# A change to a kernel

A Trainium2 kernel in raw Bass. Each change is traced through the code before it is run; then its result is given, and at the end why.

## The inputs

From the reference program:

~~~python
D_MODEL = 1024
BATCH = 1
SEQ = 512
DEPTH = 1
CHUNK = 64
D_MIX = D_MODEL
D_POOL = D_MIX // 2
D_LRU = D_MIX - D_POOL
POOL_WINDOWS = (2, 4, 8, 16)
POOL_GROUPS = len(POOL_WINDOWS)
POOL_GW = D_POOL // POOL_GROUPS
LRU_HEADS = 8
LRU_HD = D_LRU // LRU_HEADS
CONV_W = 4
LRU_C = 8.0
PEER_HEADS = 8
PEER_NKEYS = 128
PEER_N = PEER_NKEYS * PEER_NKEYS
PEER_DKEY = 256
PEER_TOPK = 16
PEER_BLOCK = 128
LN_EPS = 1e-5
ALPHA = (2.0 * DEPTH) ** 0.25
BETA = (8.0 * DEPTH) ** -0.25
kernel_name = "hybrid_pool_rglru_peer_deepnorm_adaln"
_drawn_inputs = setup_inputs
def setup_inputs(seed: int = 0) -> dict:
    key = jax.random.key(seed)
    ks = jax.random.split(key, 32)
    f32 = jnp.float32
    D = D_MODEL
    L = DEPTH
    def nrm(k, shape, s):
        return jax.random.normal(k, shape, f32) * s
    gate_slots = jnp.repeat(jnp.array([0.0, 0.0, 1.0, 0.0, 0.0, 1.0], f32), D)
    a_c = jax.random.uniform(ks[15], (L, D_LRU), f32, 0.9, 0.999)
    a0 = a_c ** (1.0 / LRU_C)
    return {
        "x": nrm(ks[0], (BATCH, SEQ, D), 1.0),
        "c": nrm(ks[1], (BATCH, D), 1.0),
        "ln0_g": 1.0 + nrm(ks[2], (D,), 0.02),
        "ln0_b": nrm(ks[3], (D,), 0.02),
        "ada_w": nrm(ks[4], (L, D, 6 * D), 0.2 * D ** -0.5),
        "ada_b": gate_slots + nrm(ks[5], (L, 6 * D), 0.02),
        "w_in": nrm(ks[6], (L, D, D_POOL + 2 * D_LRU), D ** -0.5),
        "pool_w": nrm(ks[7], (L, POOL_GROUPS, POOL_GW, POOL_GW), POOL_GW ** -0.5),
        "pool_scale": 1.0 + nrm(ks[8], (L, D_POOL), 0.02),
        "conv_w": nrm(ks[9], (L, CONV_W, 1, D_LRU), CONV_W ** -0.5),
        "conv_b": nrm(ks[10], (L, D_LRU), 0.02),
        "lru_wa": nrm(ks[11], (L, LRU_HEADS, LRU_HD, LRU_HD), LRU_HD ** -0.5),
        "lru_ba": nrm(ks[12], (L, LRU_HEADS, LRU_HD), 0.02),
        "lru_wx": nrm(ks[13], (L, LRU_HEADS, LRU_HD, LRU_HD), LRU_HD ** -0.5),
        "lru_bx": nrm(ks[14], (L, LRU_HEADS, LRU_HD), 0.02),
        "lru_lambda": jnp.log(a0) - jnp.log1p(-a0),
        "w_out": nrm(ks[16], (L, D_MIX, D), BETA * D_MIX ** -0.5),
        "ln1_g": 1.0 + nrm(ks[17], (L, D), 0.02),
        "ln1_b": nrm(ks[18], (L, D), 0.02),
        "peer_wq": nrm(ks[19], (L, D, PEER_HEADS * PEER_DKEY), D ** -0.5),
        "peer_k1": nrm(ks[20], (L, PEER_NKEYS, PEER_DKEY // 2), (PEER_DKEY // 2) ** -0.5),
        "peer_k2": nrm(ks[21], (L, PEER_NKEYS, PEER_DKEY // 2), (PEER_DKEY // 2) ** -0.5),
        "peer_u": nrm(ks[22], (L, PEER_N, D), D ** -0.5),
        "peer_v": nrm(ks[23], (L, PEER_N, D), BETA),
        "ln2_g": 1.0 + nrm(ks[24], (L, D), 0.02),
        "ln2_b": nrm(ks[25], (L, D), 0.02),
    }
def setup_inputs(seed=0):
    import zlib
    import numpy as np
    out = dict(_drawn_inputs(seed))
    spreads = {}
    factors = {'lru_ba': 19.445, 'lru_bx': 5.725, 'ln2_g': 8.167, 'ln2_b': 8.021, 'pool_scale': 2.791}
    for name, (base, spread) in spreads.items():
        noise = np.random.default_rng([zlib.crc32(name.encode()), seed]).standard_normal(out[name].shape)
        drawn = base * np.exp(spread * noise) if base else spread * noise
        out[name] = __import__('jax').numpy.asarray(drawn.astype(out[name].dtype))
    for name, factor in factors.items():
        out[name] = (out[name] * factor).astype(out[name].dtype)
    return out
~~~

## The kernel

This version passes the check below. Parts that the changes do not touch are left out, as marked.

~~~python
from contextlib import ExitStack
import concourse.bass as bass
from concourse import mybir
from concourse.alu_op_type import AluOpType as ALU
F32 = mybir.dt.float32
F32R = mybir.dt.float32r
F16 = mybir.dt.float16
U32 = mybir.dt.uint32
ACT = mybir.ActivationFunctionType
AX = mybir.AxisListType
P = 128
D = 1024
KD = D // P
S = 512
TB = S // P
NMOD = 6
WINDOWS = (2, 4, 8, 16)
NG = len(WINDOWS)
CONV_W = 4
H = 8
DK = 256
NK = 128
K = 16
PICKS = H * K
CHUNK_C = 512
PIECES = ([("ada", j) for j in range(4)] + [("win", 1), ("ada", 4), ("ada", 5), ("win", 0), ("ada", 6), ("ada", 7)]
          + [("win", 2), ("ada", 8), ("ada", 9), ("wout", 0), ("wout", 1), ("ada", 10)]
          + [("wq", 0), ("ada", 11), ("wq", 1), ("wq", 2), ("wq", 3)])
GATE_PIECES = (4, 5, 10, 11)
SLOTS = 4
SLOT_OF = [n % SLOTS for n in range(len(PIECES) - 5)] + [0, 3, 1, 2, 3]
CAND_A = 4 * K
CAND = CAND_A + (K - 4) * 4
LN_EPS = 1e-5
ALPHA = 2.0 ** 0.25
LRU_C = 8.0
DROPPED = -3.0e38
PAD_P = max(WINDOWS)
PAD_C = 4
NT = NK
GT = 2
RT = 2 * GT
OUTS = 2 * TB
TOK = 8
STAGE_T = 64
NST = S // STAGE_T
T_TURN, T_RANK, T_SCATTER, T_STORE = 22, 24, 4 * TB, 8
T_EARLY = T_RANK + T_SCATTER + T_STORE
GATE_UP = 2.0 ** 15
COLS = {}
# ... lines 51 to 56 left out
NCOLS = _n
ROWS = ("ln0_g", "ln0_b", "ln1_g", "ln1_b", "ln2_g", "ln2_b", "gate1_b", "gate2_b")
FIN_POOL = 2
Y_BANKS = 6
BANKS_RANK = (7, 1)
BANKS_SCATTER = (7, 6)
AT_SCORES = (6, 12)
AT_EXP = 20
C_ID, C_IOTA, C_ONE, C_MEAN, C_EPS, C_CNT = 0, P, 2 * P, 3 * P, 3 * P + 1, 3 * P + 2
NCONST = C_CNT + NG * PAD_P
class Chain:
    def __init__(self, eng, sem, reg=None, per=0):
        self.eng, self.sem, self.reg, self.per, self.n = eng, sem, reg, per, 0
    def link(self, ins):
        ins.then_inc(self.sem, 1)
        self.n += 1
        self.eng.wait_ge(self.sem, self.n if self.reg is None else self.reg * self.per + self.n)
def build(nc, x, cols, rows, consts, ada_w, w_in, w_out, wq, pool_w, wa, wx, k1t, k2t, ut, v, out):
    ctx = ExitStack()
    with ctx:
        def sb(name, shape, dt=F32):
            return ctx.enter_context(nc.sbuf_tensor(name, shape, dt))
        def sem(name):
            return ctx.enter_context(nc.semaphore(name))
        gates = nc.dram_tensor("gates_dram", [NT // 2, P, NST, 2 * STAGE_T], F32, kind="Internal").ap()
        early = nc.dram_tensor("early_dram", [T_EARLY, P, S], F32, kind="Internal").ap()
        bank = [ctx.enter_context(nc.psum_tensor(f"bank{i}", [P, 512], F32)) for i in range(8)]
# ... lines 84 to 97 left out
        hsum = sb("hsum", [P, H, KD])
        hmean = sb("hmean", [P, H, KD])
        before = ExitStack()
        ARENA = 23552
        hT = before.enter_context(nc.sbuf_tensor("hT", [P, KD, S], F32))
        wbuf = before.enter_context(nc.sbuf_tensor("wbuf", [P, SLOTS * KD * CHUNK_C], F32))
        arena = before.enter_context(nc.sbuf_tensor("arena", [P, ARENA], F32))
        before.close()
        h_hi = sb("h_hi", [P, KD, S], F32R)
# ... lines 107 to 124 left out
        def vec(name, j=None):
            a, b = COLS[name]
            return col[:, a:b] if j is None else col[:, a + j:a + j + 1]
        silu_c = sc[:, 0:8]
        scale1, bias1, scale2, bias2 = (sc[:, 8 * n:8 * n + 8] for n in (1, 2, 3, 4))
# ... lines 130 to 132 left out
        h2T = wbuf[:, 3 * KD * CHUNK_C:].rearrange("p (k n) -> p k n", k=KD)
        piece_buf = wbuf[:, :].rearrange("p (s k n) -> p s k n", s=SLOTS, k=KD)
# ... lines 135 to 187 left out
                "decay_ready", "a_ready", "tanh_ready", "b_square_ready", "b_root_ready", "gated_x_ready",
                "gelu_ready", "lru_ready", "mod_part_ready", "gate_bias_landed", "gate_rows_ready", "y_summed", "y_read",
                "residual_scaled", "residual_ready"))
        (s_hmean, s_centre, s_qmm, s_qev, s_smm, s_sev, s_routed, s_eq, s_eqmul, s_e1e2, s_qsd,
         s_shift, s_exp, s_wt, s_hot, s_scmm, s_scev) = (
            sem(n) for n in (
                "head_mean_ready", "wq_centred", "q_summed", "q_ready", "scores_summed", "scores_ready",
                "scores_ranked", "match_ready", "match_times_index", "experts_ready",
                "q_sd_ready", "values_shifted", "exp_ready", "weights_ready",
                "onehots_ready", "scatter_bank_full", "scatter_bank_read"))
        s_hhi, s_hlo, s_uhi, s_ulo, s_vhi, s_vlo, s_whi, s_wlo, s_keyof = (
            sem(n) for n in ("h_hi_ready", "h_lo_ready", "u_hi_ready", "u_lo_ready", "v_hi_ready", "v_lo_ready",
                             "weighted_hi_ready", "weighted_lo_ready", "key_table_ready"))
# ... lines 201 to 208 left out
        s_cv, s_cl, s_cs, s_cf, s_ff = (sem(n) for n in ("vector_step", "route_step", "softmax_step",
                                                   "final_step", "final_stats"))
        src = {"ada": ada_w, "win": w_in, "wout": w_out, "wq": wq}
        at_piece = {p: n for n, p in enumerate(PIECES)}
        ada_order = [j for name, j in PIECES if name == "ada"]
        win_order = [j for name, j in PIECES if name == "win"]
        def piece(name, j):
            return piece_buf[:, SLOT_OF[at_piece[(name, j)]]]
        def wait_piece(eng, name, j):
            n = at_piece[(name, j)]
            eng.wait_ge(s_piece[SLOT_OF[n]], 16 * SLOT_OF[:n + 1].count(SLOT_OF[n]))
        def used_up(n):
            name, j = PIECES[n]
            if name == "ada":
                return s_part, ada_order.index(j) + 1
            if name == "win":
                return s_zmm, 4 * (win_order.index(j) + 1)
            if name == "wout":
                return s_ymm, 2 * TB
            return s_centre, 2 * (j + 1)
        def query_weights(h, half):
            at = (h % 2) * DK + half * P
            return piece("wq", h // 2)[:, :, at:at + P]
        def both_of(tables, at):
            return tables[:, :, bass.ds(at, TOK)].unsqueeze(2).to_broadcast([P, 2, P, TOK])
        def of(table, at):
            return table[:, bass.ds(at, TOK)].unsqueeze(1).to_broadcast([P, P, TOK])
# ... lines 236 to 247 left out
            def load_u(i, c):
                tile = i * RT + (c + RT)
                sp.wait_ge(s_ulo, i * RT + (c + 1))
                sp.dma_start(u_raw[:, c % RT:c % RT + 1], ut[bass.ds(tile, 1)]
                             .rearrange("a p k n -> p a k n")).then_inc(s_u[c % RT], 16)
            def store_early(i, c):
                tile = i * RT + c
                sp.wait_ge(s_act, i * RT + (c + 1))
                sp.dma_start(early[bass.ds(tile, 1)].rearrange("a p n -> p a n"),
                             gelu_out[:, c % GT:c % GT + 1, :]).then_inc(s_spill[c % GT], 16)
# ... lines 258 to 320 left out
        def _(pool):
            def load_rows(g, b):
                for row, name in ((row_g, g), (row_b, b)):
                    r = ROWS.index(name)
                    pool.dma_start(row[:, :], rows[r:r + 1, :].to_broadcast([P, D])).then_inc(s_rows, 16)
            def load_gate_bias(name):
                r = ROWS.index(name)
                pool.dma_start(row_gate[:, :], rows[r:r + 1, :].to_broadcast([P, D])).then_inc(s_gatein, 16)
# ... lines 329 to 335 left out
            pool.dma_start(pw, pool_w.rearrange("g i j -> i g j")).then_inc(s_gatew, 16)
            def affine(nth, n):
                if n == 0:
                    pool.wait_ge(s_tr, KD * (nth + 1))
                    pool.wait_ge(s_rows, 32 * (nth + 1))
                tb = n % TB
                if n < TB:
                    pool.tensor_tensor(xt[:, tb, :], xt[:, tb, :], row_g[:, :], ALU.mult).then_inc(s_x0mul, 1)
                else:
                    pool.wait_ge(s_x0mul, TB * nth + tb + 1)
                    pool.tensor_tensor(xt[:, tb, :], xt[:, tb, :], row_b[:, :], ALU.add).then_inc(s_x0, 1)
            pool.wait_ge(s_piece[3], 16)
            load_rows("ln0_g", "ln0_b")
# ... lines 349 to 353 left out
            pool.wait_ge(s_sig, 8)
            for c in range(4):
                pool.tensor_tensor(gi[:, c, :], gi[:, c, :], xc[:, c, :], ALU.mult).then_inc(s_ix, 1)
            pool.wait_ge(s_ymm, 2 * TB)
            pool.wait_ge(s_yres, 2 * TB)
            load_gate_bias("gate2_b")
            def centre(h):
                pool.wait_ge(s_hmean, h + 1)
                w = piece("wq", h // 2)[:, :, (h % 2) * DK:(h % 2 + 1) * DK]
                pool.tensor_tensor(w, w, hmean[:, h, :].unsqueeze(2).to_broadcast([P, KD, DK]), ALU.add
                                   ).then_inc(s_centre, 1)
            def lo_wq(h):
                for half in range(2):
                    pool.wait_ge(s_qhi, 2 * h + half + 1)
                    pool.tensor_tensor(u_lo[:, half], query_weights(h, half), u_hi[:, half].bitcast(F32), ALU.subtract
                                       ).then_inc(s_qlo, 1)
            pool.dma_start(keys[:, 0, :], k1t).then_inc(s_keys, 16)
            pool.dma_start(keys[:, 1, :], k2t).then_inc(s_keys, 16)
            for a in range(4):
                centre(a)
                lo_wq(a)
            for h, ahead in enumerate(((), (4, 5), (6, 7), ())):
                for a in ahead:
                    centre(a)
                    lo_wq(a)
                pool.wait_ge(s_eq, h + 1)
                eb = eq_b.rearrange("p (t j) a -> p t j a", t=TB)
                pool.tensor_tensor(eb, eb, s_posf[:, 1].unsqueeze(2).to_broadcast([P, TB, K, K]),
                                   ALU.mult).then_inc(s_eqmul, 1)
            def split_u(i, c):
                pool.wait_ge(s_uhi, i * RT + (c + 1))
                pool.tensor_tensor(u_lo[:, c % GT], u_raw[:, c % RT], u_hi[:, c % GT].bitcast(F32), ALU.subtract
                                   ).then_inc(s_ulo, 1)
            def split_v(s, n):
                pool.wait_ge(s_vhi, n + 1)
                pool.tensor_tensor(v_lo[:, s, :], v_raw[:, s, :], v_hi[:, s, :].bitcast(F32), ALU.subtract
                                   ).then_inc(s_vlo, 1)
# ... lines 391 to 422 left out
            for tb in range(FIN_POOL):
                pool.wait_ge(s_fnorm, tb + 1)
                pool.tensor_tensor(xt[:, tb, :], xt[:, tb, :], row_g[:, :], ALU.mult).then_inc(s_fing, 1)
                pool.wait_ge(s_fing, tb + 1)
                pool.tensor_tensor(xt[:, tb, :], xt[:, tb, :], row_b[:, :], ALU.add).then_inc(s_fin[tb], 1)
        @block.scalar
        def _(act):
# ... lines 430 to 434 left out
            act.wait_ge(s_absl, 1)
            act.activation(t4[2], t4[0], ACT.Exp, scale=-1.0).then_inc(s_expl, 1)
            def root_of_variance(nth):
                for tb in range(TB):
                    act.wait_ge(s_aggr, TB * nth + tb + 1)
                    act.activation(sd[:, tb:tb + 1], mv[:, tb, 1:2], ACT.Sqrt, bias=eps).then_inc(s_sd, 1)
            def modulate(nth, banks, scale, bias):
                act.wait_ge(s_sc, nth + 1)
                for k in range(KD):
                    made = bank[banks[k % len(banks)]][:, :]
                    act.wait_ge(s_tr, KD * nth + k + 1)
                    if nth:
                        act.activation(h_hi[:, k, :], made, ACT.Identity, bias=bias[:, k:k + 1],
                                       scale=scale[:, k:k + 1]).then_inc(s_hhi, 1)
                    act.activation((hT, h2T)[nth][:, k, :], made, ACT.Identity, bias=bias[:, k:k + 1],
                                   scale=scale[:, k:k + 1]).then_inc(s_h, 1)
            root_of_variance(0)
            modulate(0, (2, 3, 4, 5), scale1, bias1)
            act.wait_ge(s_zero, 4)
            for n in range(12):
                dst = (zx[:, n % 4, PAD_C:], zp[:, n % 4, PAD_P:], zg[:, n % 4, :])[n // 4]
                act.wait_ge(s_zmm, n + 1)
                act.activation(dst, bank[n % 2][:, :], ACT.Copy).then_inc(s_zev, 1)
            act.wait_ge(s_zev, 12)
            for c in range(4):
                act.activation(zg[:, c, :], zg[:, c, :], ACT.Gelu_apprx_tanh).then_inc(s_gelu, 1)
            for n in range(8):
                c, dst, bias = n // 2, (gr, gi)[n % 2], ("lru_ba", "lru_bx")[n % 2]
                act.wait_ge(s_gmm, n + 1)
                act.activation(dst[:, c, :], bank[4 + n % 2][:, :], ACT.Sigmoid, bias=vec(bias, c)).then_inc(s_sig, 1)
            for g in range(NG):
                act.wait_ge(s_poolmm, g + 1)
# ... lines 467 to 470 left out
            for c in range(4):
                act.activation(pa[:, c, PAD_P:], gr[:, c, :], ACT.Exp, scale=decay[:, c:c + 1]).then_inc(s_a, 1)
            act.wait_ge(s_a, 4)
            for c in range(4):
                act.activation(gr[:, c, :], gr[:, c, :], ACT.Tanh, scale=ndecay[:, c:c + 1]).then_inc(s_th, 1)
            for c in range(4):
                act.wait_ge(s_bsq, c + 1)
                act.activation(pb[:, c, PAD_P:], pb[:, c, PAD_P:], ACT.Sqrt).then_inc(s_sqrt, 1)
            root_of_variance(1)
            act.wait_ge(s_part, len(ada_order))
            modulate(1, (4, 5), scale2, bias2)
            def hi_wq(h, half):
                act.wait_ge(s_centre, h + 1)
                if h:
                    act.wait_ge(s_qmm, 2 * h + half - 1)
                act.activation(u_hi[:, half], query_weights(h, half), ACT.Copy).then_inc(s_qhi, 1)
            def queries(i, par, h, first):
                if not first:
                    act.wait_ge(s_smm, h - 1)
                for half in range(2):
                    act.wait_ge(s_qmm, h * 2 + (half + 1))
                    act.activation(qT[:, par, half, :], bank[half][:, :], ACT.Copy)
                    act.activation(sq[:, par, half, :], bank[half][:, :], ACT.Square).then_inc(s_qev, 1)
                    if h + 1 < H:
                        hi_wq(h + 1, half)
            def scores(par, h, first):
                act.wait_ge(s_smm, h + 1)
                if not first:
                    act.wait_ge(s_routed, h - 1)
                for b in range(2):
                    act.activation(s_all[:, par, 2 * b:2 * b + 2, :],
                                   bank[(2, 5)[par] + b][:, :].rearrange("p (t n) -> p t n", t=2), ACT.Copy
                                   ).then_inc(s_sev, 1)
            def hi_u(i, c):
                act.wait_ge(s_u[c % RT], i * 16 + 16 * (c // RT + 1))
                if c >= GT or not isinstance(i, int):
                    act.wait_ge(s_amm, i * RT + (c - (GT - 1)))
                act.activation(u_hi[:, c % GT], u_raw[:, c % RT], ACT.Copy).then_inc(s_uhi, 1)
            def early_gelu(i, c, banks):
                act.wait_ge(s_amm, i * RT + (c + 1))
                if c >= GT or not isinstance(i, int):
                    act.wait_ge(s_spill[c % GT], i * 32 + 16 * (c // GT))
                act.activation(gelu_out[:, c % GT, :], bank[banks[c % GT]][:, :], ACT.Gelu_apprx_tanh
                               ).then_inc(s_act, 1)
                hi_u(i, c + GT)
            def rank_tiles(a, b):
                for n in range(a, b):
                    early_gelu(0, n, BANKS_RANK)
            act.wait_ge(s_ymm, 2 * TB)
            hi_wq(0, 0)
            hi_wq(0, 1)
            queries(0, 0, 0, True)
            queries(0, 1, 1, True)
            scores(0, 0, True)
# ... lines 525 to 534 left out
            scores(1, H - 1, False)
            act.activation(pk[:, 0, :], bank[4][:, 0:TB * H], ACT.Sqrt, bias=eps).then_inc(s_qsd, 1)
            rank_tiles(AT_SCORES[1], AT_EXP)
            act.wait_ge(s_shift, 1)
            act.activation(vs, wt, ACT.Exp).then_inc(s_exp, 1)
            rank_tiles(AT_EXP, T_TURN)
            for n, (dst, scale) in enumerate(((i1T, 1.0), (i2T, 1.0), (wT[:, 0:S // 2], GATE_UP), (wT[:, S // 2:], GATE_UP))):
                act.wait_ge(s_scmm, n + 1)
                src_at = slice(0, S) if n < 2 else slice((n - 2) * S // 2, (n - 1) * S // 2)
                act.activation(dst, bank[n][:, src_at], ACT.Copy, scale=scale).then_inc(s_scev, 1)
            for n in range(T_TURN, T_RANK):
                early_gelu(0, n, BANKS_SCATTER)
# ... lines 547 to 558 left out
            def hi_v(s, landed, free):
                act.wait_ge(s_v[s], landed)
                if free is not None:
                    act.wait_ge(s_vmm, free)
                act.activation(v_hi[:, s, :], v_raw[:, s, :], ACT.Copy).then_inc(s_vhi, 1)
# ... lines 564 to 569 left out
            def gelu(i, c, first):
                act.wait_ge(s_amm, i * RT + (c + 1))
                if first:
                    act.wait_ge(s_spill[c % GT], 16 * T_EARLY // GT)
                else:
                    act.wait_ge(s_w, i * RT + (c - (GT - 1)))
                act.activation(gelu_out[:, c % GT, :], bank[c % RT][:, :], ACT.Gelu_apprx_tanh).then_inc(s_act, 1)
# ... lines 577 to 600 left out
            for tb in range(TB):
                act.wait_ge(s_ff, tb + 1)
                act.activation(sd[:, tb:tb + 1], mv[:, tb, 1:2], ACT.Sqrt, bias=eps).then_inc(s_fsd, 1)
                act.wait_ge(s_frs, tb + 1)
                act.activation(xt[:, tb, :], xt[:, tb, :], ACT.Identity, bias=nmean[:, tb:tb + 1],
                               scale=rstd[:, tb:tb + 1]).then_inc(s_fnorm, 1)
        @block.tensor
        def _(pe):
            def modulation(j):
                n = ada_order.index(j)
                pe.wait_ge(s_part, n + 1)
                if j in GATE_PIECES:
                    mm = pe.matmul(bank[(6, 3)[j % 2]][:, :], ones, part[:, n % 2, :], start=True, stop=True)
                else:
                    for m in range(4):
                        mm = pe.matmul(bank[7][:, 4 * j + m:4 * j + m + 1], part[:, n % 2, m * P:(m + 1) * P],
                                       ones[:, 0:1], start=True, stop=True)
                mm.then_inc(s_modmm, 1)
            def transposes(nth, banks, chunks=range(KD)):
                pe.wait_ge(s_ln, TB * (nth + 1))
                for k in chunks:
                    if k >= len(banks):
                        pe.wait_ge(s_h, KD * nth + k - len(banks) + 1)
                    for tb in range(TB):
                        mm = pe.transpose(bank[banks[k % len(banks)]][:, tb * P:(tb + 1) * P],
                                          xt[:, tb, k * P:(k + 1) * P], ident)
                    mm.then_inc(s_tr, 1)
            pe.wait_ge(s_cst, 16)
            transposes(0, (2, 3, 4, 5), range(4))
            for j in range(4):
                modulation(j)
            transposes(0, (2, 3, 4, 5), range(4, KD))
            pe.wait_ge(s_h, KD)
            for n in range(12):
                wait_piece(pe, "win", win_order[n // 4])
# ... lines 636 to 664 left out
            def mixer_output(n, chunks):
                for k in chunks:
                    mm = pe.matmul(bank[n % Y_BANKS][:, :], yT[:, k, (n // 2) * P:(n // 2 + 1) * P],
                                   piece("wout", n % 2)[:, k, :], start=(k == 0), stop=(k == KD - 1))
                return mm
# ... lines 670 to 672 left out
            for n in range(2 * TB):
                if n >= Y_BANKS:
                    pe.wait_ge(s_yres, n - Y_BANKS + 1)
                mixer_output(n, range(NG if n < Y_BANKS else 0, KD)).then_inc(s_ymm, 1)
            transposes(1, (4, 5))
            pe.wait_ge(s_yres, 2 * TB)
            modulation(10)
            modulation(11)
            def thrice(out, k, n, pairs):
                (a_hi, a_lo), (b_hi, b_lo) = pairs
                pe.matmul(out, a_hi, b_hi, start=(k == 0), stop=False)
                pe.matmul(out, a_hi, b_lo, start=False, stop=False)
                return pe.matmul(out, a_lo, b_hi, start=False, stop=(k == n - 1))
            def queries(par, h, first):
                for half in range(2):
                    pe.wait_ge(s_qlo, 2 * h + half + 1)
                    if not first:
                        pe.wait_ge(s_qev, h * 2 + (half - 1))
                    for k in range(KD):
                        if first:
                            pe.wait_ge(s_hlo, k + 1)
                        mm = thrice(bank[half][:, :], k, KD, ((u_hi[:, half, k, :], u_lo[:, half, k, :]),
                                                              (h_hi[:, k, :], h_lo[:, k, :])))
                    mm.then_inc(s_qmm, 1)
            def scores(par, h, first, var_at):
                pe.wait_ge(s_qev, h * 2 + 2)
                if not first:
                    pe.wait_ge(s_sev, h * 2 - 2)
                for tb in range(TB):
                    for half in range(2):
                        at = (tb % 2) * DK + half * NK
                        pe.matmul(bank[(2, 5)[par] + tb // 2][:, at:at + NK],
                                  qT[:, par, half, tb * P:(tb + 1) * P], keys[:, half, :], start=True, stop=True)
                for tb in range(TB):
                    for half in range(2):
                        mm = pe.matmul(bank[4][:, var_at(tb)], sq[:, par, half, tb * P:(tb + 1) * P], mean_col,
                                       start=(half == 0), stop=(half == 1))
                mm.then_inc(s_smm, 1)
            def static_at(h):
                return lambda tb: slice(h * TB + tb, h * TB + tb + 1)
            def register_at(h):
                return lambda tb: bass.ds(h * TB + tb, 1)
            pe.wait_ge(s_h, 2 * KD)
            pe.wait_ge(s_yres, 2 * TB)
            queries(0, 0, True)
            queries(1, 1, False)
            pe.wait_ge(s_keys, 32)
# ... lines 720 to 730 left out
            def expert_inputs(i, c, b, free, chunks=range(KD)):
                if 0 in chunks:
                    pe.wait_ge(s_ulo, i * RT + (c + 1))
                    if free is not None:
                        pe.wait_ge(s_act, free)
                for k in chunks:
                    mm = thrice(bank[b][:, :], k, KD, ((u_hi[:, c % GT, k, :], u_lo[:, c % GT, k, :]),
                                                       (h_hi[:, k, :], h_lo[:, k, :])))
                if KD - 1 in chunks:
                    mm.then_inc(s_amm, 1)
# ... lines 741 to 783 left out
            def values(g2, o, n, first):
                t, d = slice(o // 2 * P, (o // 2 + 1) * P), slice(o % 2 * 512, (o % 2 + 1) * 512)
                if not first:
                    pe.wait_ge(s_acc, n - 3)
                for j in range(GT):
                    s = GT * g2 + j
                    mm = thrice(bank[4 + o % 4][:, :], j, GT, ((w_hi[:, s, t], w_lo[:, s, t]),
                                                               (v_hi[:, s, d], v_lo[:, s, d])))
                mm.then_inc(s_vmm, 1)
# ... lines 793 to 819 left out
        def _(ve):
            steps = Chain(ve, s_cv)
            link = steps.link
            def block_stats(tb):
                for b in range(2):
                    last = ve.bn_stats(st[:, tb, b, :], xt[:, tb, b * 512:(b + 1) * 512])
                link(last)
                ve.bn_aggr(mv[:, tb, :], st[:, tb, :, :]).then_inc(s_aggr, 1)
            def normalise(nth, tb):
                ve.wait_ge(s_sd, TB * nth + tb + 1)
                link(ve.reciprocal(rstd[:, tb:tb + 1], sd[:, tb:tb + 1]))
                ve.wait_ge(s_aggr, TB * nth + tb + 1)
                ve.tensor_scalar(xt[:, tb, :], xt[:, tb, :], mv[:, tb, 0:1], rstd[:, tb:tb + 1],
                                 ALU.subtract, ALU.mult).then_inc(s_ln, 1)
            def partial_modulation(j):
                n = ada_order.index(j)
                wait_piece(ve, "ada", j)
                if n >= 2:
                    ve.wait_ge(s_modmm, n - 1)
                for k in range(KD):
                    if k == 0:
                        link(ve.tensor_scalar(part[:, n % 2, :], piece("ada", j)[:, k, :], silu_c[:, k:k + 1],
                                              None, ALU.mult))
                        continue
                    last = ve.scalar_tensor_tensor(out=part[:, n % 2, :], in0=piece("ada", j)[:, k, :],
                                                   scalar=silu_c[:, k:k + 1], in1=part[:, n % 2, :],
                                                   op0=ALU.mult, op1=ALU.add)
                    if k < KD - 1:
                        link(last)
                last.then_inc(s_part, 1)
            def add_gate_row(nth):
                ve.wait_ge(s_gatein, 16 * (nth + 1))
                for b in range(2):
                    ve.wait_ge(s_modmm, ada_order.index(GATE_PIECES[2 * nth + b]) + 1)
                    part_row = row_gate[:, b * 512:(b + 1) * 512]
                    ve.tensor_tensor(part_row, part_row, bank[(6, 3)[b]][:, :], ALU.add).then_inc(s_rowg, 1)
            def read_mod(a, b, pieces):
                ve.wait_ge(s_modmm, pieces)
                o = COLS["ada_b"][0]
                link(ve.tensor_tensor(mod[:, a:b], bank[7][:, a:b], col[:, o + a:o + b], ALU.add))
            def scales(shift, scale, g, b, out_scale, out_bias):
                ve.scalar_tensor_tensor(out=out_scale, in0=mod[:, scale:scale + 8], scalar=1.0, in1=vec(g),
                                        op0=ALU.add, op1=ALU.mult)
                link(ve.scalar_tensor_tensor(out=out_bias, in0=mod[:, scale:scale + 8], scalar=1.0, in1=vec(b),
                                             op0=ALU.add, op1=ALU.mult))
                ve.tensor_tensor(out_bias, out_bias, mod[:, shift:shift + 8], ALU.add).then_inc(s_sc, 1)
# ... lines 866 to 936 left out
            for c in range(4):
                ve.wait_ge(s_th, c + 1)
                ve.scalar_tensor_tensor(out=pb[:, c, PAD_P:], in0=pb[:, c, PAD_P:], scalar=1.0, in1=gr[:, c, :],
                                        op0=ALU.add, op1=ALU.mult).then_inc(s_bsq, 1)
            for c in range(4):
                ve.wait_ge(s_sqrt, c + 1)
# ... lines 943 to 951 left out
                ve.tensor_tensor(yT[:, NG + c, :], xc[:, c, :], zg[:, c, :], ALU.mult).then_inc(s_lru, 1)
            read_mod(24, 40, 10)
            scales(24, 32, "ln1_g", "ln1_b", scale2, bias2)
            ve.wait_ge(s_rowg, 2)
            ve.wait_ge(s_x0, TB)
            ve.wait_ge(s_lru, 4)
            partial_modulation(10)
            for tb in range(TB):
                for half in range(2):
                    n = 2 * tb + half
                    ve.wait_ge(s_ymm, n + 1)
                    ve.tensor_tensor(zg[:, n % 4, :], bank[n % Y_BANKS][:, :], row_gate[:, half * 512:(half + 1) * 512],
                                     ALU.mult).then_inc(s_yres, 1)
                ve.wait_ge(s_yres, 2 * tb + 2)
                for half in range(2):
                    piece_x = xt[:, tb, half * 512:(half + 1) * 512]
# ... lines 968 to 972 left out
                    normalise(1, tb - 1)
                else:
                    partial_modulation(11)
            normalise(1, TB - 1)
            def head_means(i):
                for par in range(2):
                    w = piece_buf[:, bass.ds(i, 1), :, par * DK:(par + 1) * DK]
                    last = ve.tensor_reduce(hsum[:, bass.ds(i * 2 + par, 1), :], w, AX.X, ALU.add)
                return last
            def scaled_means(i):
                last = ve.tensor_scalar(hmean[:, bass.ds(i * 2, 1), :], hsum[:, bass.ds(i * 2, 1), :],
                                        -1.0 / DK, None, ALU.mult).then_inc(s_hmean, 1)
                ve.tensor_scalar(hmean[:, bass.ds(i * 2 + 1, 1), :], hsum[:, bass.ds(i * 2 + 1, 1), :],
                                 -1.0 / DK, None, ALU.mult).then_inc(s_hmean, 1)
            def top_k(parts, step, done=None):
                for val, idx, data in parts:
                    last = ve.max(val[:, 0:8], data)
                step(last)
                for val, idx, data in parts:
                    ve.max_index(idx[:, 0:8], val[:, 0:8], data)
                for val, idx, data in parts:
                    last = ve.match_replace(data, val[:, 0:8], data, DROPPED)
                step(last)
                for val, idx, data in parts:
                    last = ve.max(val[:, 8:16], data)
                step(last)
                for val, idx, data in parts:
                    last = ve.max_index(idx[:, 8:16], val[:, 8:16], data)
                return last
            ci = c_idx.rearrange("p t k -> p (t k)").bitcast(U32)
            dci = [dec[:, n, :].bitcast(U32) for n in range(4)]
            ka, kb, low = dec[:, 4, :], dec[:, 5, :], dec[:, 6, :]
            iota16 = iota[:, 0:K].unsqueeze(1).to_broadcast([P, TB * K, K])
            def route(par, h, chain, on_pool):
                def step(ins):
                    chain.link(ins)
                    ve.sem_inc(s_turn, 1)
                ve.wait_ge(s_sev, h * 2 + 2)
                ve.sem_inc(s_turn, 1)
                last = top_k([(s_val[:, half, tb, :], s_pos[:, half, tb, :].bitcast(U32),
                               s_all[:, par, tb, half * NK:(half + 1) * NK])
                              for tb in range(TB) for half in range(2)], step)
                last.then_inc(s_routed, 1)
                ve.wait_ge(s_routed, h + 1)
                ve.tensor_copy(s_posf, s_pos.bitcast(U32))
                ve.tensor_tensor(cand[:, :, 0:CAND_A].rearrange("p t (a b) -> p t a b", a=4),
                                 s_val[:, 0, :, 0:4].unsqueeze(3).to_broadcast([P, TB, 4, K]),
                                 s_val[:, 1, :, :].unsqueeze(2).to_broadcast([P, TB, 4, K]), ALU.add)
                step(ve.tensor_tensor(cand[:, :, CAND_A:].rearrange("p t (a b) -> p t a b", a=K - 4),
                                      s_val[:, 0, :, 4:].unsqueeze(3).to_broadcast([P, TB, K - 4, 4]),
                                      s_val[:, 1, :, 0:4].unsqueeze(2).to_broadcast([P, TB, K - 4, 4]), ALU.add))
                step(top_k([(c_val[:, tb, :], c_idx[:, tb, :].bitcast(U32), cand[:, tb, :]) for tb in range(TB)], step))
                ve.tensor_copy(vs[:, :, bass.ds(h * K, K)], c_val)
                ve.tensor_scalar(dci[0], ci, 2, None, ALU.logical_shift_right)
                ve.tensor_scalar(dci[1], ci, 4, None, ALU.logical_shift_right)
                ve.tensor_scalar(dci[2], ci, 12, None, ALU.bitwise_and)
                step(ve.tensor_scalar(dci[3], ci, 3, None, ALU.bitwise_and))
                ve.scalar_tensor_tensor(out=ka, in0=dci[0], scalar=-12.0, in1=dci[1], op0=ALU.add, op1=ALU.max)
                step(ve.scalar_tensor_tensor(out=low, in0=ci, scalar=float(CAND_A), in1=dci[2],
                                             op0=ALU.is_lt, op1=ALU.mult))
                step(ve.tensor_tensor(kb, low, dci[3], ALU.add))
                ve.tensor_tensor(eq_b, kb.unsqueeze(2).to_broadcast([P, TB * K, K]), iota16, ALU.is_equal
                                 ).then_inc(s_eq, 1)
                step(ve.tensor_tensor(eq_a, ka.unsqueeze(2).to_broadcast([P, TB * K, K]), iota16, ALU.is_equal))
                ea = eq_a.rearrange("p (t j) a -> p t j a", t=TB)
                eb = eq_b.rearrange("p (t j) a -> p t j a", t=TB)
                last = ve.tensor_tensor(ea, ea, s_posf[:, 0].unsqueeze(2).to_broadcast([P, TB, K, K]), ALU.mult)
                if not on_pool:
                    last = ve.tensor_tensor(eb, eb, s_posf[:, 1].unsqueeze(2).to_broadcast([P, TB, K, K]), ALU.mult)
                step(last)
                ve.tensor_reduce(e1[:, :, bass.ds(h * K, K)], ea, AX.X, ALU.add)
                if on_pool:
                    ve.wait_ge(s_eqmul, h + 1)
                ve.tensor_reduce(e2[:, :, bass.ds(h * K, K)], eb, AX.X, ALU.add).then_inc(s_e1e2, 1)
            wait_piece(ve, "wq", 0)
            link(head_means(0))
            scaled_means(0)
            for k in range(KD):
                ve.wait_ge(s_hhi, k + 1)
                ve.wait_ge(s_h, KD + k + 1)
                ve.tensor_tensor(h_lo[:, k, :], h2T[:, k, :], h_hi[:, k, :].bitcast(F32), ALU.subtract
                                 ).then_inc(s_hlo, 1)
            add_gate_row(1)
            wait_piece(ve, "wq", 1)
            link(head_means(1))
            scaled_means(1)
            wait_piece(ve, "wq", 2)
            wait_piece(ve, "wq", 3)
            per = 1 + 2 * STEPS_ROUTE
            with ve.Fori(0, 2) as i:
                chain = Chain(ve, s_cl, i, per)
                chain.link(head_means(i + 2))
                scaled_means(i + 2)
                route(0, i * 2, chain, True)
                route(1, i * 2 + 1, chain, True)
                assert chain.n == per, chain.n
            chain = Chain(ve, s_cl)
            chain.n = 2 * per
            for h in range(4, H):
                route(h % 2, h, chain, False)
            link = Chain(ve, s_cs).link
            ve.wait_ge(s_qsd, 1)
            link(ve.reciprocal(pk[:, 1, :], pk[:, 0, :]))
            v4 = vs.rearrange("p t (h k) -> p t h k", h=H)
            w4 = wt.rearrange("p t (h k) -> p t h k", h=H)
            full = [P, TB, H, K]
            link(ve.tensor_tensor(v4, v4, pk[:, 1, :].rearrange("p (h t) -> p t h", h=H).unsqueeze(3).to_broadcast(full),
                                  ALU.mult))
            ve.tensor_tensor(w4, v4, v4[:, :, :, 0:1].to_broadcast(full), ALU.subtract).then_inc(s_shift, 1)
            ve.tensor_copy(key_of, iota.unsqueeze(2).to_broadcast([P, P, TOK]))
            ve.wait_ge(s_exp, 1)
# ... lines 1084 to 1107 left out
            def split_u(i, c):
                ve.wait_ge(s_uhi, i * RT + (c + 1))
                ve.tensor_tensor(u_lo[:, c % GT], u_raw[:, c % RT], u_hi[:, c % GT].bitcast(F32), ALU.subtract
                                 ).then_inc(s_ulo, 1)
# ... lines 1112 to 1130 left out
            def add_up(o, n):
                ve.wait_ge(s_vmm, n + 1)
                part = acc[:, o // 2, (o % 2) * 512:(o % 2 + 1) * 512]
                ve.tensor_tensor(part, part, bank[4 + o % 4][:, :], ALU.add).then_inc(s_acc, 1)
            def group(i, g2, first, is_early, ahead, last):
                g = i * 2 + g2
                if not first:
                    ve.wait_ge(s_acc, g * OUTS)
                for j in range(GT):
                    if not last:
                        c = (g2 + 1) * GT + j
                        weigh(i, c, is_early, None if first else g * OUTS)
                        if ahead:
                            split_u(i, c + GT)
                    for o in range(j * OUTS // GT, (j + 1) * OUTS // GT):
                        add_up(o, g * OUTS + o)
# ... lines 1147 to 1167 left out
            def scale_and_bias(tb):
                ve.wait_ge(s_fsd, tb + 1)
                link(ve.reciprocal(rstd[:, tb:tb + 1], sd[:, tb:tb + 1]))
                ve.scalar_tensor_tensor(out=nmean[:, tb:tb + 1], in0=mv[:, tb, 0:1], scalar=-1.0,
                                        in1=rstd[:, tb:tb + 1], op0=ALU.mult, op1=ALU.mult).then_inc(s_frs, 1)
# ... lines 1173 to 1190 left out
STEPS_ROUTE = 13
def constants():
    import numpy as np
    a = np.zeros((P, NCONST), np.float32)
    a[:, C_ID:C_ID + P] = np.eye(P)
    a[:, C_IOTA:C_IOTA + P] = np.arange(P)
    a[:, C_ONE:C_ONE + P] = 1.0
    a[:, C_MEAN] = 1.0 / DK
    a[:, C_EPS] = LN_EPS
    for g, w in enumerate(WINDOWS):
        for t in range(PAD_P):
            a[:, C_CNT + g * PAD_P + t] = 1.0 / min(t + 1, w)
    return a
def kernel(x, c, ln0_g, ln0_b, ada_w, ada_b, w_in, pool_w, pool_scale, conv_w, conv_b,
# ... lines 1205 to 1209 left out
    def chunks(a):
        return np.asarray(a).reshape(-1, P).T
    def pieces(w):
        w = np.asarray(w).reshape(KD, P, -1, CHUNK_C)
        return np.ascontiguousarray(w.transpose(2, 1, 0, 3))
# ... lines 1215 to 1228 left out
    ins = {n: nc.dram_tensor(n + "_dram", a.shape, F32, kind="ExternalInput").ap() for n, a in arrays.items()}
    out = nc.dram_tensor("out_dram", (S, D), F32, kind="ExternalOutput").ap()
# ... lines 1231 to 1235 left out
~~~

## The check

Each version is built for the chip and then run in the instruction-level simulator with its race detector on. The run must end, and the outputs must be finite and agree with the reference within bounds. A version can fail by a data race, a semaphore race, a deadlock, NaN or inf, wrong values, a read of memory that it has not written, or a refusal by the build. The simulator fills memory that was never written with NaN and refuses most reads of bytes that still belong to an earlier tile.

## Change 1, to the kernel above

~~~diff
--- before.py
+++ after.py
@@ -57,6 +57,7 @@
 NCOLS = _n
 ROWS = ("ln0_g", "ln0_b", "ln1_g", "ln1_b", "ln2_g", "ln2_b", "gate1_b", "gate2_b")
 FIN_POOL = 2
+BANKS_H = (4, 5, 0, 1)
 Y_BANKS = 6
 BANKS_RANK = (7, 1)
 BANKS_SCATTER = (7, 6)
@@ -188,11 +189,11 @@
                 "decay_ready", "a_ready", "tanh_ready", "b_square_ready", "b_root_ready", "gated_x_ready",
                 "gelu_ready", "lru_ready", "mod_part_ready", "gate_bias_landed", "gate_rows_ready", "y_summed", "y_read",
                 "residual_scaled", "residual_ready"))
-        (s_hmean, s_centre, s_qmm, s_qev, s_smm, s_sev, s_routed, s_eq, s_eqmul, s_e1e2, s_qsd,
+        (s_hmean, s_centre, s_qmm, s_qev, s_smm, s_sev, s_routed, s_e1e2, s_qsd,
          s_shift, s_exp, s_wt, s_hot, s_scmm, s_scev) = (
             sem(n) for n in (
                 "head_mean_ready", "wq_centred", "q_summed", "q_ready", "scores_summed", "scores_ready",
-                "scores_ranked", "match_ready", "match_times_index", "experts_ready",
+                "scores_ranked", "experts_ready",
                 "q_sd_ready", "values_shifted", "exp_ready", "weights_ready",
                 "onehots_ready", "scatter_bank_full", "scatter_bank_read"))
         s_hhi, s_hlo, s_uhi, s_ulo, s_vhi, s_vlo, s_whi, s_wlo, s_keyof = (
@@ -354,14 +355,15 @@
             pool.wait_ge(s_sig, 8)
             for c in range(4):
                 pool.tensor_tensor(gi[:, c, :], gi[:, c, :], xc[:, c, :], ALU.mult).then_inc(s_ix, 1)
-            pool.wait_ge(s_ymm, 2 * TB)
-            pool.wait_ge(s_yres, 2 * TB)
-            load_gate_bias("gate2_b")
             def centre(h):
                 pool.wait_ge(s_hmean, h + 1)
                 w = piece("wq", h // 2)[:, :, (h % 2) * DK:(h % 2 + 1) * DK]
                 pool.tensor_tensor(w, w, hmean[:, h, :].unsqueeze(2).to_broadcast([P, KD, DK]), ALU.add
                                    ).then_inc(s_centre, 1)
+            centre(0)
+            pool.wait_ge(s_ymm, 2 * TB)
+            pool.wait_ge(s_yres, 2 * TB)
+            load_gate_bias("gate2_b")
             def lo_wq(h):
                 for half in range(2):
                     pool.wait_ge(s_qhi, 2 * h + half + 1)
@@ -369,17 +371,10 @@
                                        ).then_inc(s_qlo, 1)
             pool.dma_start(keys[:, 0, :], k1t).then_inc(s_keys, 16)
             pool.dma_start(keys[:, 1, :], k2t).then_inc(s_keys, 16)
-            for a in range(4):
-                centre(a)
-                lo_wq(a)
-            for h, ahead in enumerate(((), (4, 5), (6, 7), ())):
-                for a in ahead:
-                    centre(a)
-                    lo_wq(a)
-                pool.wait_ge(s_eq, h + 1)
-                eb = eq_b.rearrange("p (t j) a -> p t j a", t=TB)
-                pool.tensor_tensor(eb, eb, s_posf[:, 1].unsqueeze(2).to_broadcast([P, TB, K, K]),
-                                   ALU.mult).then_inc(s_eqmul, 1)
+            lo_wq(0)
+            for h in range(1, H):
+                centre(h)
+                lo_wq(h)
             def split_u(i, c):
                 pool.wait_ge(s_uhi, i * RT + (c + 1))
                 pool.tensor_tensor(u_lo[:, c % GT], u_raw[:, c % RT], u_hi[:, c % GT].bitcast(F32), ALU.subtract
@@ -443,11 +438,9 @@
                 for k in range(KD):
                     made = bank[banks[k % len(banks)]][:, :]
                     act.wait_ge(s_tr, KD * nth + k + 1)
-                    if nth:
-                        act.activation(h_hi[:, k, :], made, ACT.Identity, bias=bias[:, k:k + 1],
-                                       scale=scale[:, k:k + 1]).then_inc(s_hhi, 1)
-                    act.activation((hT, h2T)[nth][:, k, :], made, ACT.Identity, bias=bias[:, k:k + 1],
-                                   scale=scale[:, k:k + 1]).then_inc(s_h, 1)
+                    dst, done = ((hT, s_h), (h_hi, s_hhi))[nth]
+                    act.activation(dst[:, k, :], made, ACT.Identity, bias=bias[:, k:k + 1],
+                                   scale=scale[:, k:k + 1]).then_inc(done, 1)
             root_of_variance(0)
             modulate(0, (2, 3, 4, 5), scale1, bias1)
             act.wait_ge(s_zero, 4)
@@ -477,8 +470,6 @@
                 act.wait_ge(s_bsq, c + 1)
                 act.activation(pb[:, c, PAD_P:], pb[:, c, PAD_P:], ACT.Sqrt).then_inc(s_sqrt, 1)
             root_of_variance(1)
-            act.wait_ge(s_part, len(ada_order))
-            modulate(1, (4, 5), scale2, bias2)
             def hi_wq(h, half):
                 act.wait_ge(s_centre, h + 1)
                 if h:
@@ -493,6 +484,10 @@
                     act.activation(sq[:, par, half, :], bank[half][:, :], ACT.Square).then_inc(s_qev, 1)
                     if h + 1 < H:
                         hi_wq(h + 1, half)
+            act.wait_ge(s_ymm, 2 * TB)
+            hi_wq(0, 0)
+            hi_wq(0, 1)
+            modulate(1, BANKS_H, scale2, bias2)
             def scores(par, h, first):
                 act.wait_ge(s_smm, h + 1)
                 if not first:
@@ -516,9 +511,6 @@
             def rank_tiles(a, b):
                 for n in range(a, b):
                     early_gelu(0, n, BANKS_RANK)
-            act.wait_ge(s_ymm, 2 * TB)
-            hi_wq(0, 0)
-            hi_wq(0, 1)
             queries(0, 0, 0, True)
             queries(0, 1, 1, True)
             scores(0, 0, True)
@@ -621,6 +613,8 @@
                 for k in chunks:
                     if k >= len(banks):
                         pe.wait_ge(s_h, KD * nth + k - len(banks) + 1)
+                        if nth:
+                            pe.wait_ge(s_hhi, k - len(banks) + 1)
                     for tb in range(TB):
                         mm = pe.transpose(bank[banks[k % len(banks)]][:, tb * P:(tb + 1) * P],
                                           xt[:, tb, k * P:(k + 1) * P], ident)
@@ -674,7 +668,7 @@
                 if n >= Y_BANKS:
                     pe.wait_ge(s_yres, n - Y_BANKS + 1)
                 mixer_output(n, range(NG if n < Y_BANKS else 0, KD)).then_inc(s_ymm, 1)
-            transposes(1, (4, 5))
+            transposes(1, BANKS_H)
             pe.wait_ge(s_yres, 2 * TB)
             modulation(10)
             modulation(11)
@@ -713,6 +707,7 @@
             def register_at(h):
                 return lambda tb: bass.ds(h * TB + tb, 1)
             pe.wait_ge(s_h, 2 * KD)
+            pe.wait_ge(s_hhi, KD)
             pe.wait_ge(s_yres, 2 * TB)
             queries(0, 0, True)
             queries(1, 1, False)
@@ -952,6 +947,16 @@
                 ve.tensor_tensor(yT[:, NG + c, :], xc[:, c, :], zg[:, c, :], ALU.mult).then_inc(s_lru, 1)
             read_mod(24, 40, 10)
             scales(24, 32, "ln1_g", "ln1_b", scale2, bias2)
+            def head_means(i):
+                for par in range(2):
+                    w = piece_buf[:, bass.ds(i, 1), :, par * DK:(par + 1) * DK]
+                    last = ve.tensor_reduce(hsum[:, bass.ds(i * 2 + par, 1), :], w, AX.X, ALU.add)
+                return last
+            def scaled_means(i):
+                ve.tensor_scalar(hmean[:, bass.ds(i * 2, 1), :], hsum[:, bass.ds(i * 2, 1), :],
+                                 -1.0 / DK, None, ALU.mult).then_inc(s_hmean, 1)
+                ve.tensor_scalar(hmean[:, bass.ds(i * 2 + 1, 1), :], hsum[:, bass.ds(i * 2 + 1, 1), :],
+                                 -1.0 / DK, None, ALU.mult).then_inc(s_hmean, 1)
             ve.wait_ge(s_rowg, 2)
             ve.wait_ge(s_x0, TB)
             ve.wait_ge(s_lru, 4)
@@ -973,17 +978,10 @@
                     normalise(1, tb - 1)
                 else:
                     partial_modulation(11)
+                    wait_piece(ve, "wq", 0)
+                    link(head_means(0))
+                    scaled_means(0)
             normalise(1, TB - 1)
-            def head_means(i):
-                for par in range(2):
-                    w = piece_buf[:, bass.ds(i, 1), :, par * DK:(par + 1) * DK]
-                    last = ve.tensor_reduce(hsum[:, bass.ds(i * 2 + par, 1), :], w, AX.X, ALU.add)
-                return last
-            def scaled_means(i):
-                last = ve.tensor_scalar(hmean[:, bass.ds(i * 2, 1), :], hsum[:, bass.ds(i * 2, 1), :],
-                                        -1.0 / DK, None, ALU.mult).then_inc(s_hmean, 1)
-                ve.tensor_scalar(hmean[:, bass.ds(i * 2 + 1, 1), :], hsum[:, bass.ds(i * 2 + 1, 1), :],
-                                 -1.0 / DK, None, ALU.mult).then_inc(s_hmean, 1)
             def top_k(parts, step, done=None):
                 for val, idx, data in parts:
                     last = ve.max(val[:, 0:8], data)
@@ -1003,7 +1001,7 @@
             dci = [dec[:, n, :].bitcast(U32) for n in range(4)]
             ka, kb, low = dec[:, 4, :], dec[:, 5, :], dec[:, 6, :]
             iota16 = iota[:, 0:K].unsqueeze(1).to_broadcast([P, TB * K, K])
-            def route(par, h, chain, on_pool):
+            def route(par, h, chain):
                 def step(ins):
                     chain.link(ins)
                     ve.sem_inc(s_turn, 1)
@@ -1031,25 +1029,21 @@
                 step(ve.scalar_tensor_tensor(out=low, in0=ci, scalar=float(CAND_A), in1=dci[2],
                                              op0=ALU.is_lt, op1=ALU.mult))
                 step(ve.tensor_tensor(kb, low, dci[3], ALU.add))
-                ve.tensor_tensor(eq_b, kb.unsqueeze(2).to_broadcast([P, TB * K, K]), iota16, ALU.is_equal
-                                 ).then_inc(s_eq, 1)
+                ve.tensor_tensor(eq_b, kb.unsqueeze(2).to_broadcast([P, TB * K, K]), iota16, ALU.is_equal)
                 step(ve.tensor_tensor(eq_a, ka.unsqueeze(2).to_broadcast([P, TB * K, K]), iota16, ALU.is_equal))
                 ea = eq_a.rearrange("p (t j) a -> p t j a", t=TB)
                 eb = eq_b.rearrange("p (t j) a -> p t j a", t=TB)
-                last = ve.tensor_tensor(ea, ea, s_posf[:, 0].unsqueeze(2).to_broadcast([P, TB, K, K]), ALU.mult)
-                if not on_pool:
-                    last = ve.tensor_tensor(eb, eb, s_posf[:, 1].unsqueeze(2).to_broadcast([P, TB, K, K]), ALU.mult)
-                step(last)
+                ve.tensor_tensor(ea, ea, s_posf[:, 0].unsqueeze(2).to_broadcast([P, TB, K, K]), ALU.mult)
+                step(ve.tensor_tensor(eb, eb, s_posf[:, 1].unsqueeze(2).to_broadcast([P, TB, K, K]), ALU.mult))
                 ve.tensor_reduce(e1[:, :, bass.ds(h * K, K)], ea, AX.X, ALU.add)
-                if on_pool:
-                    ve.wait_ge(s_eqmul, h + 1)
                 ve.tensor_reduce(e2[:, :, bass.ds(h * K, K)], eb, AX.X, ALU.add).then_inc(s_e1e2, 1)
-            wait_piece(ve, "wq", 0)
-            link(head_means(0))
-            scaled_means(0)
+            ve.wait_ge(s_part, len(ada_order))
             for k in range(KD):
+                ve.wait_ge(s_tr, KD + k + 1)
+                ve.tensor_scalar(h2T[:, k, :], bank[BANKS_H[k % len(BANKS_H)]][:, :], scale2[:, k:k + 1],
+                                 bias2[:, k:k + 1], ALU.mult, ALU.add).then_inc(s_h, 1)
+                ve.wait_ge(s_h, KD + k + 1)
                 ve.wait_ge(s_hhi, k + 1)
-                ve.wait_ge(s_h, KD + k + 1)
                 ve.tensor_tensor(h_lo[:, k, :], h2T[:, k, :], h_hi[:, k, :].bitcast(F32), ALU.subtract
                                  ).then_inc(s_hlo, 1)
             add_gate_row(1)
@@ -1063,13 +1057,15 @@
                 chain = Chain(ve, s_cl, i, per)
                 chain.link(head_means(i + 2))
                 scaled_means(i + 2)
-                route(0, i * 2, chain, True)
-                route(1, i * 2 + 1, chain, True)
+                route(0, i * 2, chain)
+                route(1, i * 2 + 1, chain)
                 assert chain.n == per, chain.n
-            chain = Chain(ve, s_cl)
-            chain.n = 2 * per
-            for h in range(4, H):
-                route(h % 2, h, chain, False)
+            with ve.Fori(2, H // 2) as i:
+                chain = Chain(ve, s_cl, i, per - 1)
+                chain.n = 2
+                route(0, i * 2, chain)
+                route(1, i * 2 + 1, chain)
+                assert chain.n == per + 1, chain.n
             link = Chain(ve, s_cs).link
             ve.wait_ge(s_qsd, 1)
             link(ve.reciprocal(pk[:, 1, :], pk[:, 0, :]))
~~~

### Trace

1. Hunks in order.
   - `BANKS_H = (4, 5, 0, 1)` is added.
   - `s_eq` and `s_eqmul` go, names and semaphores together.
   - Pool: `centre(0)` moves ahead of the `s_ymm`/`s_yres` waits, the `eb` multiply goes, and the `centre`/`lo_wq` loop becomes plain.
   - Scalar: `modulate(1)` writes only `h_hi` (`s_hhi`), the `s_part` wait goes, and `hi_wq(0, *)` moves ahead of it.
   - Tensor: `transposes(1)` uses four banks and also waits on `s_hhi`. `s_hhi >= 8` is added before queries.
   - Vector: `head_means(0)` moves into the tb = 0 trip, `h2T` is now made by `tensor_scalar` from PSUM, `on_pool` goes, and heads 4..7 run in `Fori(2, 4)`.

2. Do the new banks still hold mixer data? `mixer_output(n)` uses banks 0,1,2,3,4,5,0,1, so 4, 5, 0, 1 were last filled by n = 4..7. `transposes(1)` begins with `pe.wait_ge(s_ln, 8)`. Vector's `normalise(1, 3)` follows `ve.wait_ge(s_yres, 8)`, so every reader has finished before the first transpose.

3. Reuse inside the transposes. k = 0..3 fill banks 4, 5, 0, 1. k = 4 waits `s_h >= 9` and `s_hhi >= 1`, so both readers of bank 4 are done. k = 7 waits `s_h >= 12` and `s_hhi >= 4` for bank 1. Queries then write banks 0 and 1, whose last users are k = 6 and 7; `s_h >= 16` and `s_hhi >= 8` cover both. `scores` reach banks 4 and 5 later on the same queue.

4. Can that cycle deadlock? Scalar needs `s_tr >= 9`, `s_sc >= 2` and, first, `hi_wq(0)` with `s_centre >= 1`. Pool's `centre(0)` needs `s_hmean >= 1`, raised by Vector in the tb = 0 trip, before any transpose. Vector there waits for `wq` 0, piece 16 in slot 0. Its predecessor there is ada 9 (piece 12), released at `s_part >= 10`. Ada 11 is piece 17, after it in PIECES, and `partial_modulation(11)` already waited for that piece. The exact load loop is left out.
   At k = 0 Vector raises `s_h` to 9, then waits `s_hhi >= 1` from Scalar; PE goes on to k = 4. At k = 7 all counts reach 16 and 8. `modulation(10)` and `(11)` follow and feed `add_gate_row(1)`, which Vector reaches after its loop. No cycle.

5. `hi_wq(0)` earlier: does `u_hi` lie over live arena bytes? It is allocated after `before.close()`, and the carve is partly left out. The danger would be `zg`, which Vector still uses in trips tb = 1..3 when `s_ymm` reaches 8. However, `root_of_variance(1)` stands before it on Scalar and waits `s_aggr` up to 4 + 3 + 1 = 8, the last block's statistics. That follows every residual step on the in-order Vector queue. `yT` is covered by `s_ymm >= 8`. `part` is still read by `modulation(10/11)`, but these were already unordered against `hi_wq` in the earlier order. `u_lo` waits on `s_qhi`, later still. The suspicion ends at the `s_aggr` wait.

6. `h2T` is slot 3, where ada 11 (piece 17) lived. Vector waits `s_part >= 12` before writing, and its own reads are over. `wq` 3 later lands there; the wait on that load is left out, but the last read of `h2T` is still the `s_hlo` subtract. `h_hi` begins where `hT` did, both 16 KiB. `hT`'s readers are finished, since Scalar passed `s_zmm >= 12`.

7. Operands of the new `tensor_scalar`: one PSUM tensor and two fp32 [P, 1] scalars, output in SBUF; legal. `scale2` and `bias2` were written by Vector itself, and later waited Vector steps such as `s_part >= 12` cover their completion. Vector waits `s_h >= 8 + k + 1` before reading `h2T` back, so the same-engine read-after-write is closed. Scalar's single-rounding affine against Vector's two operations differs only by last bits, which `h_lo` absorbs.

8. Do Scalar and Vector read one bank together? Both wait only `s_tr >= 8 + k + 1`, then Scalar reads bank `BANKS_H[k % 4]` into `h_hi` and Vector reads the same bank into `h2T`. Nothing orders the two reads. The Trainium skill's PSUM page states that two engines on one bank and quadrant collide, reads against reads included. Neither access writes, so no byte depends on their order; it is a race only if the check counts collisions of pure reads. The printed lines cannot settle that. This stays open as the main risk.

9. Pool without the eq work: `centre(0)`, `lo_wq(0)`, then `centre(h)`, `lo_wq(h)` for 1..7. `centre(4)` needs `s_hmean >= 5`, from the first Fori trip. `centre(6)` needs 7, from the second trip after heads 0 and 1 are routed, and their scores do not depend on head 6. `hi_wq(7)` waits `s_centre >= 8`, reached in order. No circular wait.

10. Route: `eq_b`, then `eq_a` with a step; that wait covers the earlier Vector write. Both multiplies follow, with a step on the second, then both reductions. Step count: 3 + 1 + 3 + 1 + 1 + 1 + 1 + 1 + 1 = 13, as STEPS_ROUTE says.

11. Second Fori chain: per = 27, so the first loop ends at 54. At i = 2 the first wait is 2·26 + 3 = 55, and the trip ends at 80. At i = 3 it begins at 78 + 3 = 81 and ends at 106. `chain.n` = 2 + 26 = 28 = per + 1, so the assert holds. Parity 0/1 matches h % 2, and `s_turn` ticks as often as before.

12. `s_hmean`: 0 and 1 come from the early call, 2 and 3 before the loop, 4..7 inside it, so eight in all. The old `scaled_means(0)` call is gone, so nothing is counted twice. `hsum` and `hmean` have their own storage.

13. Weighing: semaphore counts, bank reuse and loop arithmetic all close. The riskiest new access is Vector's read of the transpose bank beside Scalar's. Its overwriting is closed by `pe.wait_ge(s_hhi, k - len(banks) + 1)` with the `s_h` wait; the read-read collision remains the doubt. The forecast is a pass, with a bank conflict next.

Verdict before the run: it passes the check (chance of passing: 62 in 100).

### Result

The version failed with a data race.

~~~text
PsumBankConflict: PSUM bank conflict (core 0): Activation READ(bank4) and the earlier DVE READ(bank4) both use PSUM bank 4, partitions 0-31, and nothing orders them: the earlier instruction is DVE instruction #238 and engine Activation is only synchronized with DVE instructions through #237.
Prior Instruction I-5079 : DVE TensorScalarPtr wait:S[transposed]>=9 out=[dt.float32@wbuf_set+12288:[[16384, 128], [1, 512]]] in=[dt.float32@bank4_set:[[512, 128], [1, 512]], dt.float32@sc_set+24:[[96, 128], [1, 1]], dt.float32@sc_set+32:[[96, 128], [1, 1]]] op0=AluOpType.mult reverse0=False op1=AluOpType.add reverse1=False apply_transpose=False is_tensor_scalar_addr=False is_scalar_tensor_tensor=False is_tensor_tensor_scan=False negate_second_output=False  update:S[h_ready]++1
Current Instruction I-947 : ACT Activation wait:S[transposed]>=9 out=[dt.float32r@h_hi_set:[[4096, 128], [1, 512]]] in=[dt.float32@bank4_set:[[512, 128], [1, 512]], dt.float32@sc_set+32:[[96, 128], [1, 1]], dt.float32@sc_set+24:[[96, 128], [1, 1]], 0] func=ActivationFunctionType.Identity  update:S[h_hi_ready]++1
~~~

## Trying a fix

Step 8 found this fault: Activation I-947 and DVE I-5079 both read bank 4 after the same wait, `S[transposed]>=9`. The repair must order the two readers of each bank. Moving Vector's existing `s_hhi` wait ahead of its PSUM read supplies that for all eight chunks.

~~~diff
--- before.py
+++ after.py
@@ -1041,8 +1041,8 @@
             for k in range(KD):
                 ve.wait_ge(s_tr, KD + k + 1)
+                ve.wait_ge(s_hhi, k + 1)
                 ve.tensor_scalar(h2T[:, k, :], bank[BANKS_H[k % len(BANKS_H)]][:, :], scale2[:, k:k + 1],
                                  bias2[:, k:k + 1], ALU.mult, ALU.add).then_inc(s_h, 1)
                 ve.wait_ge(s_h, KD + k + 1)
-                ve.wait_ge(s_hhi, k + 1)
                 ve.tensor_tensor(h_lo[:, k, :], h2T[:, k, :], h_hi[:, k, :].bitcast(F32), ALU.subtract
                                  ).then_inc(s_hlo, 1)
~~~

Vector now reads each bank only after Scalar has read that chunk. Scalar's next read of the same bank, at k + 4, follows `s_tr`, whose transpose waits for both `s_h` and `s_hhi`. Scalar waits for no Vector count of the same chunk, so no cycle arises, and no total changes. The remaining risk is a fault further on that the conflict hid, such as a left-out wait around `wq` 3 or `u_hi`, or the second Fori chain. Chance of passing: 85 in 100.

The patched version passed the check.

The run confirms that ordering the two readers of each bank is enough for the check; the patched version was not run on a chip. The patch cures the fault by moving one wait. It gives up only the overlap of the two reads of one chunk, and Vector may still read one bank while Scalar reads the next. Vector's `s_tr` wait, now implied by `s_hhi`, is spare. The change otherwise stands.

## Why change 1 failed

The deciding rule comes from the Trainium skill's PSUM page: two engines on one bank and quadrant at once conflict, reads against reads included. Before the change Scalar alone read each transposed bank, twice, on its own queue. A chip would be harmed if the reads overlap: by that page the hardware does not arbitrate, raises `PSUM_COLLISION`, and colliding readers mostly get wrong data. This kernel on a chip: not run.

The trace in hindsight. Step 8 found the pair and the missing order, then misjudged it: "it is a race only if the check counts collisions of pure reads. The printed lines cannot settle that." The page the step cited calls colliding reads an error that mostly returns wrong data. "Neither access writes, so no byte depends on their order" therefore does not hold for PSUM.

Step 3 is right that PE's waits cover reuse, but they order PE against the readers, not the readers against each other. Step 13 left the collision as a doubt and forecast a pass, although two equal thresholds on `s_tr` with no wait between the reads make it possible at every k. The patched version supplies that wait.

Step 5's closing `s_aggr` argument rests partly on unprinted lines, and the message does not touch it.

To carry over. When a change gives a PSUM bank a second reader on another engine, look for a wait that puts one read after the other's completion; waiting for the same producer count does not by itself order two engines, and reads that overlap in one bank and quadrant conflict even when neither writes.
